# A change to a kernel

A Trainium2 kernel in raw Bass. Each change is traced through the code before it is run; then its result is given, and at the end why.

## The inputs

From the reference program:

~~~python
D_MODEL = 1024
BATCH = 1
SEQ = 512
DEPTH = 1
N_MIXERS = 2
N_META = 16
FOX_HEADS = 16
FOX_HEAD_DIM = D_MODEL // FOX_HEADS
FOX_Q_BLOCK = 128
HGRN_EXPAND = 128
HGRN_HEADS = D_MODEL // HGRN_EXPAND
HGRN_DK = HGRN_EXPAND
HGRN_DV = D_MODEL // HGRN_HEADS
HGRN_CHUNK = 64
FFN_HIDDEN = -(-8 * D_MODEL // (3 * 256)) * 256
N_FOX = (DEPTH + N_MIXERS - 1) // N_MIXERS
N_HGRN = DEPTH // N_MIXERS
EPS = 1e-6
GLA_HEADS = 4
GLA_DK = D_MODEL // 2 // GLA_HEADS
GLA_DV = D_MODEL // GLA_HEADS
GLA_GATE_RANK = 16
GLA_GATE_TAU = 16.0
GLA_CHUNK = 64
GLA_IN = 2 * GLA_HEADS * GLA_DK + GLA_HEADS * GLA_DV + GLA_GATE_RANK + GLA_HEADS * GLA_DV
MLA_HEADS = 8
MLA_NOPE = 128
MLA_ROPE = 64
MLA_V = D_MODEL // MLA_HEADS
MLA_Q_LORA = D_MODEL // 4
MLA_KV_LORA = D_MODEL // 8
MLA_IN = MLA_Q_LORA + MLA_KV_LORA + MLA_ROPE
MLA_SCALE = (MLA_NOPE + MLA_ROPE) ** -0.5
ROPE_THETA = 10000.0
Q_BLOCK = 128
MOE_GROUPS = 8
MOE_PER_GROUP = 8
MOE_EXPERTS = MOE_GROUPS * MOE_PER_GROUP
def setup_inputs(seed=0):
    out = dict(first_inputs(seed))
    for name, value in second_inputs(seed + 1).items():
        if name != "x":
            out[name + "_2"] = value
    return out
def setup_inputs(seed=0):
    import zlib
    import numpy as np
    out = dict(_drawn_inputs(seed))
    spreads = {}
    factors = {'attn_norm': 3.454, 'fox_q_norm': 5.936, 'fox_k_norm': 4.235, 'ffn_norm': 4.125}
    for name, (base, spread) in spreads.items():
        noise = np.random.default_rng([zlib.crc32(name.encode()), seed]).standard_normal(out[name].shape)
        drawn = base * np.exp(spread * noise) if base else spread * noise
        out[name] = __import__('jax').numpy.asarray(drawn.astype(out[name].dtype))
    for name, factor in factors.items():
        out[name] = (out[name] * factor).astype(out[name].dtype)
    return out
~~~

## The kernel

This version passes the check below. Parts that the changes do not touch are left out, as marked.

~~~python
from contextlib import ExitStack
import concourse.bass as bass
from concourse import mybir
F32 = mybir.dt.float32
F32R = mybir.dt.float32r
I32 = mybir.dt.int32
U32 = mybir.dt.uint32
ALU = mybir.AluOpType
ACT = mybir.ActivationFunctionType
AX = mybir.AxisListType.X
P = 128
EPS = 1e-6
NEG = -1e30
W_SLOTS = 2
CK_SLOTS = 4
# ... lines 16 to 21 left out
        self.eng, self.sem, self.n = eng, sem, 0
# ... lines 23 to 27 left out
    def link(self, ins):
        self.inc(ins)
        self.wait()
# ... lines 31 to 33 left out
def program(nc, x, meta_tokens, attn_norm, ffn_norm, final_norm, fox_w_in, fox_b_f, fox_q_norm, fox_k_norm,
            fox_w_out, ffn_w_in, ffn_w_out, attn_norm_2, ffn_norm_2, final_norm_2, gla_w_in, gla_w_gate,
            gla_b_gate, gla_out_norm, gla_w_o, moe_w_group, moe_w_expert, moe_w1, moe_w3, moe_w2, out):
    _, SEQ, D = x.shape
    META = meta_tokens.shape[0]
    T = SEQ // P
    KD = D // P
    HEADS = fox_b_f.shape[1]
    HD = D // HEADS
    HA = HD + 2
    FH = ffn_w_out.shape[1]
    FT = FH // P
    GH = 4
    GK = gla_w_gate.shape[2] // GH
    GV = gla_out_norm.shape[1]
    RANK = gla_w_gate.shape[1]
    QK = GH * GK
    CH = 64
# ... lines 52 to 65 left out
    with ExitStack() as ctx:
        def sb(name, cols, dt=F32):
            return ctx.enter_context(nc.sbuf_tensor(name, [P, cols], dt))
        def sem(name):
            return ctx.enter_context(nc.semaphore(name))
        ps = ctx.enter_context(nc.psum_tensor("ps", [P, 8 * 512], F32))
        def bank(b, n=1):
            return ps[:, b * 512:(b + n) * 512]
        def with_halves(name, cols, at, n):
            plain = sb(name, cols)
            return plain, nc.alloc_sbuf_tensor_at(name + "_halves", [P, n], F32R, offset=nc.sbuf_base - 4 * (cols - at))
        wring, wsplit = with_halves("wring", W_SLOTS * 4096 + CK_SLOTS * 1024, W_SLOTS * 4096, CK_SLOTS * 1024)
        big, bigr = with_halves("big", 16384, 0, 16384)
        xres_t = sb("xres", T * D)
        hT_t, hTr = with_halves("hT", KD * SEQ, 0, KD * SEQ)
        xn_t = sb("xn", T * D)
# ... lines 82 to 93 stand in the diff
        strict = sb("strict", P)
        ones = sb("ones", P)
        amask = sb("amask", P)
        gmask = sb("gmask", P)
        ss = sb("ss", 8)
        rstd = sb("rstd", 8)
        ssq = sb("ssq", 9 * HEADS)
        rsq = sb("rsq", 9 * HEADS)
        zf = sb("zf", 5 * HEADS)
# ... lines 103 to 107 left out
        rinv = sb("rinv", 64)
        decay = sb("decay", GH * NCH)
        ssg = sb("ssg", 3 * GH * T)
        half = sb("half", 2 * GH)
        alrT = xn_t[:, 0:SEQ]
        reset = xn_t[:, SEQ:2 * SEQ]
        xres = xres_t[:, :].rearrange("p (t d) -> p t d", t=T)
# ... lines 115 to 121 stand in the diff
        metan = big[0:META, D:2 * D]
        at = [0]
        def part(n):
            at[0] += n
            return arena[:, at[0] - n:at[0]]
        qa = [part(T * HA).rearrange("p (t d) -> p t d", t=T) for _ in range(2)]
        ka = [part(T * HA).rearrange("p (t d) -> p t d", t=T) for _ in range(2)]
        kam = [part(HA) for _ in range(2)]
        QT = [part(SEQ) for _ in range(2)]
        KT = [part(META + SEQ) for _ in range(2)]
        Pb = [part(META + SEQ) for _ in range(3)]
# ... lines 133 to 138 stand in the diff
        act_h = [bigr[:, f * SEQ:(f + 1) * SEQ] for f in range(FA)]
        act_l = [bigr[:, (FA + f) * SEQ:(FA + f + 1) * SEQ] for f in range(FA)]
        hTl_first = [bigr[:, (k // 2) * 4 * D + 3 * D + (k % 2) * SEQ:(k // 2) * 4 * D + 3 * D + (k % 2 + 1) * SEQ] for k in range(KD)]
        hTl_later = [bigr[:, 12288 + k * SEQ:12288 + (k + 1) * SEQ] for k in range(KD)]
        qT = big[:, 0:2048].rearrange("p (h s) -> p h s", h=GH)
        kT = big[:, 2048:4096].rearrange("p (h s) -> p h s", h=GH)
        gz = big[:, 4096:6144].rearrange("p (h s) -> p h s", h=GH)
# ... lines 146 to 155 left out
        s_w = [sem(f"weights_in_{i}") for i in range(W_SLOTS)]
        s_hi = sem("chunk_high_half")
        s_lo = sem("chunk_low_half")
        s_ck = sem("chunk_used")
        s_hf = sem("halves_summed")
        s_act = sem("hidden_split")
# ... lines 162 to 168 stand in the diff
        s_pool = sem("pool_self")
        s_ms = sem("mean_square_ready")
        s_pw = sem("root_taken")
        s_dve = sem("dve_self")
        s_act = sem("act_self")
        s_ss = sem("squares_summed")
        s_xn = sem("normed")
        s_tp = sem("transposed")
        s_tpA = sem("transposed_out_act")
        s_tpD = sem("transposed_out_dve")
        s_mB = sem("proj_done")
        s_eA = sem("proj_out_act")
        s_eD = sem("proj_out_dve")
        s_mg = sem("gate_proj_done")
# ... lines 183 to 186 left out
        s_rs = sem("head_rstd")
        s_hr = sem("head_roots")
# ... lines 189 to 257 left out
        W0 = fox_w_in[0].rearrange("(k p) n -> p k n", p=P)
        WO = fox_w_out[0].rearrange("(k p) n -> p k n", p=P)
        WI = ffn_w_in[0].rearrange("(k p) n -> p k n", p=P)
        W2 = ffn_w_out[0].rearrange("(k p) n -> p k n", p=P)
        WG = gla_w_in[0].rearrange("(k p) n -> p k n", p=P)
        WGO = gla_w_o[0].rearrange("(k p) n -> p k n", p=P)
        tiles, tile_at, tile_ready, tile_release = [], {}, {}, {}
        slot_count = [0] * W_SLOTS
# ... lines 266 to 272 stand in the diff
            view = wring[:, slot * 4096:slot * 4096 + k * cols].rearrange("p (k n) -> p k n", k=k)
            slot_count[slot] += 16 * len(parts)
            if release is None:
                chunk_at[name] = len(chunks)
                for c in range(k if cols == 512 else 1):
                    chunks.append((name, c) if cols == 512 else (name, None))
                    if ends is None or c < k - 1 and cols == 512:
                        n_ck[0] += 1
# ... lines 281 to 306 stand in the diff
        wo_end = len(chunks)
        n_ck[0] -= CK_SLOTS - 1
        n_out = 8
        halves = [(0, FA), (FA, FT)]
        out_tiles = {}
        for f0, f1 in halves:
# ... lines 313 to 315 left out
            for j in range(2):
                n_out += 4
                out_tiles[f0, j] = []
                for a in range(f0, f1, 8):
                    n = min(8, f1 - a)
                    add_tile(f"out{j}_{a}", 512, [(0, n, 0, W2[:, a:a + n, j * 512:(j + 1) * 512])],
                             ends=(s_mO, n_out) if a + n == f1 else None)
# ... lines 323 to 326 left out
        for name, c0, n in (("a", 2 * QK + D, 1), ("q", 0, 1), ("k", QK, 1), ("v", 2 * QK, 2), ("r", 2 * QK + D + RANK, 2)):
            for j in range(n):
# ... lines 329 to 333 left out
                cols = RANK if name == "a" else 512
                parts = [(0, KD, 0, WG[:, :, c0 + j * 512:c0 + j * 512 + cols])]
# ... lines 336 to 342 left out
        for j in range(2):
            add_tile(f"gwo{j}", 512, [(0, KD, 0, WGO[:, :, j * 512:(j + 1) * 512])],
                     ends=(s_mO, n_out + 4 * (j + 1)))
# ... lines 346 to 352 left out
        def chunk_views(c):
            name, k = chunks[c]
            src = tile_at[name] if k is None else tile_at[name][:, k, :]
            o = (c % CK_SLOTS) * 1024
            if k is None:
                n = src.shape[1] * src.shape[2]
                return (src,) + tuple(wsplit[:, o + i * 512:o + i * 512 + n].rearrange("p (k n) -> p k n", k=src.shape[1]) for i in range(2))
            return src, wsplit[:, o:o + 512], wsplit[:, o + 512:o + 1024]
        for end in (wo_end, ffn_end, len(chunks)):
            last_together(end)
# ... lines 363 to 369 stand in the diff
            if c == attn_end:
                act.wait_ge(s_mg, 2 * T)
            if c == gla_end:
                act.wait_ge(s_mr, 2 * T)
            act.copy(hi, src).then_inc(s_hi, 1)
        def low_half(pool, c):
            src, hi, lo = chunk_views(c)
            pool.wait_ge(s_hi, c + 1)
            pool.tensor_tensor(lo, src, hi, ALU.subtract).then_inc(s_lo, 1)
        F_ACT = [2 * KD - 1, 2 * KD + 5, 3 * KD + 1, 3 * KD + 5]
        F_POOL = [2 * KD + 4, 3 * KD, 3 * KD + 4]
# ... lines 381 to 385 left out
        def evacs(units, u):
            return sum(v[3] == units[u][3] for v in units[:u + 1])
# ... lines 388 to 446 left out
        sidx = sb("sidx", E_SLOTS, I32)
        @block.sync
        def _(sp):
            for t in range(T):
                sp.dma_start(xres[:, t, :], x[0, t * P:(t + 1) * P, :]).then_inc(s_x[t], 16)
            for w, (slot, dmas, release) in enumerate(tiles):
# ... lines 453 to 459 stand in the diff
                    sp.wait_ge(s_gu, last)
                for g, src in enumerate((W1, W3)):
                    sp.dma_start(w13[:, g, :, :].rearrange("p k n -> p (k n)"), src[e]).then_inc(s_e13[j], 16)
            def down_in(e, j, last=None):
                _, w2 = eslot(j)
                if last is not None:
                    sp.wait_ge(s_my, last)
                sp.dma_start(w2.rearrange("p k n -> p (k n)"), WW2[e]).then_inc(s_e2[j], 16)
# ... lines 468 to 470 left out
            sp.wait_ge(s_go, GH * T)
            sp.dma_start(rtw[:, :, 0:GROUPS], moe_w_group[0].rearrange("(k p) n -> p k n", p=P)).then_inc(s_rtw, 16)
            sp.dma_start(rtw[:, :, GROUPS:NR], moe_w_expert[0].rearrange("(k p) n -> p k n", p=P)).then_inc(s_rtw, 16)
# ... lines 474 to 476 left out
            sp.wait_ge(*tile_release["gwo0"])
            gate_up_in(2, 2)
            sp.wait_ge(*tile_release["gwo1"])
            gate_up_in(3, 3)
            sp.wait_ge(s_mO, out_done)
            gate_up_in(4, 4)
            gate_up_in(5, 5)
            sp.wait_ge(s_rt, 1)
            for e in range(2, 5):
                down_in(e, e)
            sp.wait_ge(s_hnd, 16 * T)
            sp.wait_ge(s_tab, 1)
# ... lines 489 to 494 left out
            sp.wait_ge(s_tabs, 2)
            n_over = sp.value_load(ovf_i[0:1, SPILL:SPILL + 1], min_val=0, max_val=SPILL)
            with sp.If(n_over > 0):
                with sp.Fori(0, n_over) as i:
                    sp.wait_ge(s_my, i + EXPERTS)
# ... lines 500 to 502 left out
            sp.wait_ge(s_fin, 1)
            for t in range(T):
                sp.wait_ge(s_fin, t + 1)
                sp.dma_start(out[0, t * P:(t + 1) * P, :], xres[:, t, :]).then_inc(s_out, 16)
            sp.wait_ge(s_out, 16 * T)
# ... lines 508 to 529 stand in the diff
                squared[0] += 1
                wait(act, s_ss, n - 1)
# ... lines 532 to 553 stand in the diff
                act.activation(scr[n % 2][0:rows, :], src, ACT.Square).then_inc(s_sqh, 1)
            def proj_out(tile):
                for u, (name, j, t, eng) in enumerate(unitsB):
                    if eng == "A" and (name, j) == tile:
# ... lines 558 to 590 stand in the diff
                act.wait_ge(s_qkt, 3 * h + i + 1)
                if h >= 2 and i == 0:
                    act.wait_ge(s_S, T * (h - 1))
                dst, gain, n = ((QT[h % 2][0:HA, :], qgain, SEQ), (KT[h % 2][0:HA, META:META + SEQ], kgain, SEQ),
                                (KT[h % 2][0:HA, 0:META], kgain, META))[i]
                act.activation(dst, bank(QB)[0:HA, 0:n], ACT.Copy, scale=gain[0:HA, :]).then_inc(s_qkA, 1)
# ... lines 597 to 604 left out
            def pt_out(s):
# ... lines 606 to 610 left out
                act.copy(PT[s % 2][:, P:P * (i + 2)], ps[:, PTB + P:PTB + P * (i + 2)]).then_inc(s_ptA, 1)
            act.wait_ge(s_rs, 9)
# ... lines 613 to 622 left out
            for t in range(T):
                act.wait_ge(s_eg, T + t + 1)
                act.activation(qkvg[:, t, 3 * D:], qkvg[:, t, 3 * D:], ACT.Sigmoid).then_inc(s_sig, 1)
# ... lines 626 to 652 left out
            def gla_proj_out(kind):
                for u, (name, j, t, eng) in enumerate(unitsG):
                    if name == kind:
                        act.wait_ge(s_mG, u + 1)
                        if name == "q":
                            act.activation(qT[:, t, :], bank(u % 8), ACT.Copy, scale=float(GK) ** -0.5).then_inc(s_gA, 1)
                        else:
                            act.activation(gz[:, t, :], bank(u % 8), ACT.Identity, bias=bgate[:, t:t + 1]).then_inc(s_gA, 1)
            def factors(h):
                act.wait_ge(s_gdv, 3 * h + 1)
                act.activation(tmp1, tmp1, ACT.Exp).then_inc(s_gac, 1)
                act.wait_ge(s_gac, 7 * h + 1)
                act.activation(tmp1, tmp1, ACT.Ln, bias=1.0).then_inc(s_gac, 1)
# ... lines 666 to 668 left out
                act.activation(Ex[0], D1, ACT.Exp, scale=1 / TAU).then_inc(s_gac, 1)
                act.activation(Ex[1], D1, ACT.Exp, scale=-1 / TAU).then_inc(s_gac, 1)
                act.activation(Ex[2], gg[:, h, :], ACT.Exp, scale=1 / TAU).then_inc(s_gac, 1)
                act.activation(Ex[3], D2, ACT.Exp, scale=1 / TAU).then_inc(s_gac, 1)
                act.activation(decay[:, h * NCH:(h + 1) * NCH].rearrange("p (c a) -> p c a", a=1),
                               gg[:, h, :].rearrange("p (c s) -> p c s", c=NCH)[:, :, CH - 1:CH],
                               ACT.Exp, scale=1 / TAU).then_inc(s_gac, 1)
# ... lines 676 to 683 left out
            for h in range(GH):
                act.wait_ge(s_gU, 2 * h + 1)
                act.copy(kst[:, h, :, :], bank(h).rearrange("p (t d) -> p t d", t=T)).then_inc(s_kst, 1)
# ... lines 687 to 707 left out
            act.activation(xw[:, T:2 * T], xw[:, T:2 * T], ACT.Exp).then_inc(s_rte, 1)
            def xT_out(b, j):
                act.wait_ge(s_mx1, b + 1)
                wait(act, s_gu, b - 1)
                act.copy(xeT[j % 2].rearrange("p k c -> p (k c)"), bank(j % 2)[:, 0:KD * C]).then_inc(s_mxA, 1)
# ... lines 713 to 717 left out
            def y_out(b, j):
# ... lines 719 to 721 left out
                act.copy(ye[j % 2][:, 0:512], bank(6 + j % 2)[0:C, :]).then_inc(s_myA, 1)
# ... lines 723 to 739 left out
            with act.If(n_over > 0):
                with act.Fori(0, n_over) as i:
                    act.wait_ge(s_mx1, i + (EXPERTS + 1))
                    act.copy(xeT[0].rearrange("p k c -> p (k c)"), bank(0)[:, 0:KD * C]).then_inc(s_mxA, 1)
# ... lines 744 to 748 left out
                    act.copy(ye[0][:, 0:512], bank(6)[0:C, :]).then_inc(s_myA, 1)
# ... lines 750 to 753 left out
        def _(pe):
            def transposes(n, ready, added=0):
                if added:
                    pe.wait_ge(s_res, added)
                for t in range(T):
                    pe.wait_ge(*ready(t))
                    for k in range(KD):
                        last = pe.transpose(bank(k)[:, t * P:(t + 1) * P], xn[:, t, k * P:(k + 1) * P], ident[:, :])
# ... lines 762 to 768 stand in the diff
                return pe.matmul(out, lhs[0], rhs[0], start=False, stop=stop)
            def chunk(name, k):
                c = chunk_at[name] + (k or 0)
                pe.wait_ge(s_lo, c + 1)
                return chunk_views(c)[1:]
# ... lines 774 to 813 stand in the diff
                for t in range(T):
                    o = b[:, t * H:(t + 1) * H]
                    pe.matmul(o, ones[0:META, :], zf[0:META, T * H:(T + 1) * H], start=True, stop=False)
                    for j in range(t):
                        pe.matmul(o, ones[:, :], zf[:, j * H:(j + 1) * H], start=False, stop=False)
# ... lines 819 to 840 stand in the diff
            banks_free(unitsB, s_eA, s_eD)
            NS = HEADS * T
            def qk(h, i):
                if i == 0:
                    pe.wait_ge(s_stage, h + 1)
# ... lines 846 to 883 left out
            def gate_step(s):
# ... lines 885 to 894 left out
                if k == KD - 1:
                    last.then_inc(s_mg, 1)
# ... lines 897 to 932 left out
            def out_projection(n, name):
                for j in range(2):
                    output_sums(j, [(f"{name}{j}", k, (hTh[k], hTl_later[k]), (lambda k=k: halves_ready(n, k)) if j == 0 else lambda: None)
                                    for k in range(KD)],
                                lambda: pe.wait_ge(s_tpD, KD * (n + 1) + 1) if j else None, together=j == 1)
# ... lines 938 to 995 left out
            for c in range(NCH):
                t, r = divmod(c, 2)
                rows = slice(r * CH, (r + 1) * CH)
                for h in range(GH):
# ... lines 1000 to 1005 left out
                    if r == 0:
                        if t >= 2:
                            pe.wait_ge(s_go, (t - 2) * GH + (h | 1) + 1)
                        last = pe.matmul(o, atm[:, h, t, :], gv[:, t, h * GV:(h + 1) * GV], start=(h % 2 == 0), stop=False,
                                         skip_group_check=True)
# ... lines 1011 to 1062 left out
            def A(b, j, n):
# ... lines 1064 to 1139 left out
        def _(dve):
# ... lines 1141 to 1145 left out
            def tp_out(n, gain):
                for k in range(KD):
                    dve.wait_ge(s_tpA, KD * n + k + 1)
                    lo = (hTl_later if n else hTl_first)[k]
                    if gain is not None:
                        dve.scalar_tensor_tensor(out=lo, in0=bank(k), scalar=gain[:, k:k + 1], in1=hTh[k], op0=ALU.mult,
                                                 op1=ALU.subtract).then_inc(s_tpD, 1)
                    else:
                        dve.tensor_tensor(lo, bank(k), hTh[k], ALU.subtract).then_inc(s_tpD, 1)
            def whole_hT(lows, which=range(KD)):
                for k in which:
                    dve.tensor_tensor(hT[:, k, :], hTh[k], lows[k], ALU.add).then_inc(s_hf, 1)
            def normed_tile(t, n_ss):
# ... lines 1159 to 1189 stand in the diff
                    dve.wait_ge(s_eD, evacs(unitsB, u))
                    dve.scalar_tensor_tensor(out=zt[:, :], in0=zf[:, :], scalar=-1.0, in1=zf[:, :], op0=ALU.mult, op1=ALU.min).then_inc(s_lf, 1)
                    dve.wait_ge(s_lf, 3)
                    dve.scalar_tensor_tensor(out=zf[:, :], in0=zf[:, :], scalar=0.0, in1=zt[:, :], op0=ALU.min, op1=ALU.subtract).then_inc(s_lf, 1)
                elif name == "c":
                    n = T * H
                    me.link(dve.memset(cc[:, :], 0.0))
                    dve.tensor_copy(cc[:, 0:n], b[:, 0:n])
# ... lines 1198 to 1203 stand in the diff
                        dve.tensor_reduce(ssq[0:rows, n * H:(n + 1) * H], scr[n % 2][0:rows, :].rearrange("p (h d) -> p h d", h=H),
                                          AX, ALU.add).then_inc(s_rs, 1)
                    dve.wait_ge(s_rs, 9)
                    dve.tensor_scalar(ssq[:, :], ssq[:, :], 1.0 / HD, EPS, ALU.mult, ALU.add).then_inc(s_rs, 1)
                    dve.wait_ge(s_hr, 2)
                    me.link(dve.tensor_tensor(newton, rsq[:, :], rsq[:, :], ALU.mult))
# ... lines 1210 to 1221 stand in the diff
                i = s % T
                n = META + P * (i + 1)
                dve.wait_ge(s_S, s + 1)
                me.link(dve.tensor_tensor(sbank(s, n - P, n), sbank(s, n - P, n), amask[:, :], ALU.add))
                me.link(dve.tensor_reduce(mxn[:, s:s + 1], sbank(s, 0, n), AX, ALU.max))
                dve.tensor_scalar(mxn[:, 64 + s:65 + s], mxn[:, s:s + 1], -1.0, None, ALU.mult).then_inc(s_mx, 1)
            def attn_out(s):
# ... lines 1229 to 1231 left out
                dve.tensor_scalar(xn[:, i, h * HD:(h + 1) * HD], bank(OB)[:, 0:HD], rinv[:, s:s + 1], None, ALU.mult).then_inc(s_o, 1)
            def gate_out(g):
                j, t = divmod(g, T)
                dve.wait_ge(s_mg, g + 1)
                dve.tensor_copy(qkvg[:, t, 3 * D + j * 512:3 * D + (j + 1) * 512], bank(GB)).then_inc(s_eg, 1)
# ... lines 1237 to 1250 left out
            for t in range(T):
                dve.wait_ge(s_sig, t + 1)
                dve.tensor_tensor(xn[:, t, :], xn[:, t, :], qkvg[:, t, 3 * D:], ALU.mult).then_inc(s_og, 1)
# ... lines 1254 to 1264 left out
            def norm_tile(n_ss, n_res):
                def norm(t):
                    dve.wait_ge(s_res, n_res + T + t + 1)
                    dve.wait_ge(s_ss, n_ss + t + 1)
                    rms_scale(rstd[:, t:t + 1], ss[:, t:t + 1], D)
                    dve.tensor_scalar(xn[:, t, :], xres[:, t, :], rstd[:, t:t + 1], None, ALU.mult).then_inc(s_xn, 1)
# ... lines 1271 to 1273 left out
            def hidden_values(f0, f1):
                for f in range(f0, f1):
# ... lines 1276 to 1280 left out
                    dve.tensor_tensor(act_l[f - f0], prod[f % 2], act_h[f - f0], ALU.subtract).then_inc(s_act, 1)
            def second_input(t):
                dve.wait_ge(s_row, 16)
                dve.wait_ge(s_res, 16 + T + t + 1)
                dve.wait_ge(s_ss, 10 + NORMS.index((0, t)))
# ... lines 1286 to 1296 left out
            def gla_proj_out(kind, jj):
                for u, (name, j, t, eng) in enumerate(unitsG):
# ... lines 1299 to 1302 left out
                    if name == "a":
                        dve.tensor_copy(alrT[0:RANK, :], b[0:RANK, :]).then_inc(s_gD, 1)
# ... lines 1305 to 1521 left out
            def mean_square(t):
                dve.wait_ge(s_ss, 21 + t + 1)
# ... lines 1524 to 1537 left out
        def _(pool):
# ... lines 1539 to 1561 left out
            pool.memset(ss[:, 7:8], 0.0).then_inc(s_cst, 1)
            rooted = Count(pool, s_pw)
            def root(v):
                pool.wait_ge(s_ms, rooted.n + 1)
                rooted.inc(pool.tensor_tensor(v, v, half[0:v.shape[0], 0:v.shape[1]], ALU.pow))
# ... lines 1567 to 1574 stand in the diff
            low_halves(0, attn_end)
            H = HEADS
            pool.wait_ge(s_rs, 9)
            for b in range(2):
                me.inc(pool.memset(qa[b][:, :, HD:HD + 1], 1.0))
                me.inc(pool.memset(ka[b][:, :, HD + 1:HA], 1.0))
                me.inc(pool.memset(kam[b][0:META, HD + 1:HA], 1.0))
            me.wait()
            pool.wait_ge(s_hr, 3)
# ... lines 1584 to 1588 left out
            for h in range(H):
# ... lines 1590 to 1600 left out
                pool.tensor_copy(kam[b][0:META, HD:HD + 1], ncc[0:META, T * H + h:T * H + h + 1]).then_inc(s_stage, 1)
# ... lines 1602 to 1608 left out
            pool.dma_start(gainrow[:, :], ffn_norm_2.to_broadcast([P, D])).then_inc(s_row2, 16)
            pool.wait_ge(s_tp, KD * 4 + 1)
# ... lines 1611 to 1613 left out
            ends = [ffn_end + c for c in F_POOL] + [gla_end]
            for h in range(GH):
                low_halves(ends[h - 1] if h else ffn_end + CK_SLOTS, ends[h])
                if h == 0:
                    pool.wait_ge(s_gD, evacs(unitsG, kl))
# ... lines 1619 to 1623 left out
            for t in range(T):
                pool.wait_ge(s_er, 2 * t + 2)
                v = gr[:, t, :].rearrange("p (h n) -> p h n", h=GH)
                pool.tensor_tensor(v, v, outn[:, :].unsqueeze(1).to_broadcast([P, GH, GV]), ALU.mult).then_inc(s_gr, 1)
# ... lines 1628 to 1633 left out
            pool.dma_start(gainrow[:, :], final_norm_2.rearrange("(a n) -> a n", a=1).to_broadcast([P, D])).then_inc(s_row2, 16)
            pool.wait_ge(s_tp, KD * 5 + 1)
            small = dict(base=0, allow_small_or_imprecise_dtypes=True)
# ... lines 1637 to 1726 left out
def kernel(**inputs):
# ... lines 1728 to 1733 left out
    for name in _INS:
        a = _np.ascontiguousarray(inputs[name])
        arrays[f"in_{name}_dram"] = a
        args.append(nc.dram_tensor(f"in_{name}_dram", a.shape, _mybir.dt.from_np(a.dtype), kind="ExternalInput").ap())
    args.append(nc.dram_tensor("out_0_dram", inputs["x"].shape, _mybir.dt.float32, kind="ExternalOutput").ap())
# ... lines 1739 to 1741 left out
~~~

## The check

Each version is built for the chip and then run in the instruction-level simulator with its race detector on. The run must end, and the outputs must be finite and agree with the reference within bounds. A version can fail by a data race, a semaphore race, a deadlock, NaN or inf, wrong values, a read of memory that it has not written, or a refusal by the build. The simulator fills memory that was never written with NaN and refuses most reads of bytes that still belong to an earlier tile. The race detector takes semaphore waits and drains, with what follows from them, as order. Queue order serves between TensorE's matmuls and transposes, except in the row-tile case below; on another engine it does not order a compute instruction's write after an earlier compute instruction's read, whatever the distance. It also counts as data races, when nothing orders them, two engines on one PSUM bank and 32-partition quadrant, reads included; two matmuls from different row tiles of one tiling mode into one bank and quadrant; and two Pool instructions in which different Q7 cores both read or both write the same 16 partitions, the cores being counted from each operand's start partition. A wait on an engine's compute instruction covers its earlier compute instructions. Most reads of SBUF or PSUM bytes last written under another tensor's name are refused, padding included.

## Change 1, to the kernel above

~~~diff
--- before.py
+++ after.py
@@ -82,12 +82,12 @@
         mkv = sb("mkv", 2 * D)
         arena, hTm2 = with_halves("arena", 6144, 3328, 2 * KD * META)
         gainrow = sb("gainrow", D)
-        gcols = sb("gcols", 3 * KD)
+        NGAIN = 3 * KD + GH + 2
+        gcol = sb("gcol", NGAIN)
+        gcols, bgate = gcol[:, 0:3 * KD], gcol[:, 3 * KD:3 * KD + GH]
+        qgain, kgain = gcol[:, NGAIN - 2:NGAIN - 1], gcol[:, NGAIN - 1:NGAIN]
         outn = sb("outn", GV)
-        qgain = sb("qgain", 1)
-        kgain = sb("kgain", 1)
         bf = sb("bf", HEADS)
-        bgate = sb("bgate", GH)
         wgate = sb("wgate", QK)
         ident = sb("ident", P)
         tri = sb("tri", P)
@@ -115,7 +115,7 @@
         hT = wring[:, W_SLOTS * 4096:].rearrange("p (k s) -> p k s", k=KD)
         hTh = [hTr[:, k * SEQ:(k + 1) * SEQ] for k in range(KD)]
         xn = xn_t[:, :].rearrange("p (t d) -> p t d", t=T)
-        hTm = big[:, 2 * D:2 * D + KD * META].rearrange("p (k s) -> p k s", k=KD)
+        hTm = arena[:, 3584:3584 + KD * META].rearrange("p (k s) -> p k s", k=KD)
         hTm_h, hTm_l = (hTm2[:, i * KD * META:(i + 1) * KD * META].rearrange("p (k s) -> p k s", k=KD) for i in range(2))
         qkvg = big[:, :].rearrange("p (t n) -> p t n", t=T)
         metax = big[0:META, 0:D]
@@ -133,6 +133,8 @@
         PT = [part(5 * P) for _ in range(2)]
         scr = [arena[:, 4096:5120], arena[:, 5120:6144]]
         newton = arena[:, 4096:4096 + 9 * HEADS]
+        gain_rows = arena[0:NGAIN, 0:P]
+        fT = arena[0:HEADS, 1536:1536 + SEQ]
         sg = [arena[:, 0:512], arena[:, 512:1024]]
         prod = [arena[:, 1024:1536], arena[:, 1536:2048]]
         FA = FT // 4 * 2 + 2
@@ -162,7 +164,11 @@
         s_x = [sem(f"x_in_{t}") for t in range(T)]
         s_meta = sem("meta_in")
         s_small = sem("small_in")
-        s_gain = sem("first_gain_in")
+        s_first = sem("first_weights_in")
+        s_gz = sem("gain_rows_zeroed")
+        s_gin = sem("gain_rows_in")
+        s_gT = sem("gain_rows_transposed")
+        s_gain = sem("gain_columns_ready")
         s_row = sem("gainrow_in")
         s_row2 = sem("later_gainrow_in")
         s_cst = sem("constants_made")
@@ -266,7 +272,7 @@
         chunks, chunk_at = [], {}
         released = []
         n_ck = [0]
-        def add_tile(name, cols, parts, release=None, ends=None):
+        def add_tile(name, cols, parts, release=None, ends=None, hold=None):
             w = len(tiles)
             slot = w % W_SLOTS
             k = max(a + n for a, n, _, _ in parts)
@@ -281,26 +287,28 @@
                         released.append((s_ck, n_ck[0]))
                     else:
                         released.append(ends)
-                release = (s_lo, len(chunks))
+                release = hold or (s_lo, len(chunks))
             tiles.append((slot, [(view[:, a:a + n, c:c + s.shape[2]], s) for a, n, c, s in parts], release))
             tile_at[name], tile_ready[name], tile_release[name] = view, (s_w[slot], slot_count[slot]), release
         unitsB = []
-        for name, c0, n in (("k", D, 2), ("q", 0, 2), ("f", 4 * D, 1), ("v", 2 * D, 2), ("g", 3 * D, 2)):
-            for j in range(n):
-                if name == "f":
-                    unitsB.append((name, j, 0, "D"))
-                elif name == "v" and j == 1:
-                    unitsB.append(("c", 0, 0, "D"))
-                if name != "f":
-                    for t in range(T + (name in "kv")):
-                        if name != "g":
-                            unitsB.append((name, j, t, "AD"[t % 2]))
-                cols = HEADS if name == "f" else 512
-                parts = [(0, KD, 0, W0[:, :, c0 + j * 512:c0 + j * 512 + cols])]
-                if name == "g":
-                    add_tile(f"{name}{j}", cols, parts, release=(s_mg, T * (j + 1)))
-                else:
-                    add_tile(f"{name}{j}", cols, parts, ends=(s_mB, len(unitsB)))
+        for name, j in (("k", 0), ("f", 0), ("k", 1), ("q", 0), ("q", 1), ("v", 0), ("v", 1), ("g", 0), ("g", 1)):
+            c0 = {"q": 0, "k": D, "v": 2 * D, "g": 3 * D, "f": 4 * D}[name] + j * 512
+            cols = HEADS if name == "f" else 512
+            parts = [(0, KD, 0, W0[:, :, c0:c0 + cols])]
+            if name == "f":
+                unitsB += [("f", 0, 0, "D"), ("ft", 0, 0, "D")]
+                add_tile("f0", cols, parts, ends=(s_mB, len(unitsB) - 1))
+            elif name == "g":
+                add_tile(f"{name}{j}", cols, parts, release=(s_mg, T * (j + 1)))
+            else:
+                unitsB += [(name, j, t, "AD"[t % 2]) for t in range(T)]
+                ends = (s_mB, len(unitsB))
+                if name in "kv":
+                    unitsB.append((name, j, T, "A"))
+                add_tile(f"{name}{j}", cols, parts, ends=ends, hold=(s_mB, len(unitsB)) if name in "kv" else None)
+            if (name, j) == ("k", 1):
+                unitsB.append(("c", 0, 0, "D"))
+        first_of = {v[:2]: u for u, v in reversed(list(enumerate(unitsB)))}
         attn_end = len(chunks)
         for j in range(2):
             add_tile(f"wo{j}", 512, [(0, KD, 0, WO[:, :, j * 512:(j + 1) * 512])], ends=(s_mO, 4 * (j + 1)))
@@ -363,7 +371,9 @@
         def high_half(act, c):
             name, k = chunks[c]
             src, hi, _ = chunk_views(c)
-            if c == chunk_at[name]:
+            if c == 0:
+                act.wait_ge(s_first, 16)
+            elif c == 4 or c == chunk_at[name] and name != "k0":
                 act.wait_ge(*tile_ready[name])
             if c >= CK_SLOTS:
                 act.wait_ge(*released[c - CK_SLOTS])
@@ -453,7 +463,16 @@
                 if w >= W_SLOTS:
                     sp.wait_ge(*tiles[w - W_SLOTS][2])
                 for dst, src in dmas:
-                    sp.dma_start(dst, src).then_inc(s_w[slot], 16)
+                    if w == 0:
+                        for k in range(0, KD, 4):
+                            sp.dma_start(dst[:, k:k + 4, :], src[:, k:k + 4, :]).then_inc(s_w[slot] if k else s_first, 16)
+                    else:
+                        sp.dma_start(dst, src).then_inc(s_w[slot], 16)
+                if w == W_SLOTS - 1:
+                    sp.dma_start(bf[:, :], fox_b_f.to_broadcast([P, HEADS])).then_inc(s_small, 16)
+                    sp.dma_start(outn[:, :], gla_out_norm.to_broadcast([P, GV])).then_inc(s_small, 16)
+                    sp.dma_start(wgate[0:RANK, :], gla_w_gate[0]).then_inc(s_small, 16)
+                    sp.dma_start(gainrow[:, :], final_norm.rearrange("(a n) -> a n", a=1).to_broadcast([P, D])).then_inc(s_row, 16)
             def gate_up_in(e, j, last=None):
                 w13, _ = eslot(j)
                 if last is not None:
@@ -508,22 +527,16 @@
         @block.scalar
         def _(act):
             me = Count(act, s_act)
-            small = [
-                (gcols[:, KD:2 * KD], ffn_norm[0].rearrange("(k p) -> p k", p=P)),
-                (gcols[:, 2 * KD:3 * KD], attn_norm_2[0].rearrange("(k p) -> p k", p=P)),
-                (qgain[0:HD, :], fox_q_norm.rearrange("a p -> p a")),
-                (kgain[0:HD, :], fox_k_norm.rearrange("a p -> p a")),
-                (bgate[:, :], gla_b_gate[0].rearrange("(k p) -> p k", p=P)),
-                (bf[:, :], fox_b_f.to_broadcast([P, HEADS])),
-                (outn[:, :], gla_out_norm.to_broadcast([P, GV])),
-                (wgate[0:RANK, :], gla_w_gate[0]),
-            ]
             act.dma_start(metax, meta_tokens).then_inc(s_meta, 16)
-            with nc.allow_non_contiguous_dma("small gains, once"):
-                act.dma_start(gcols[:, 0:KD], attn_norm[0].rearrange("(k p) -> p k", p=P)).then_inc(s_gain, 16)
-                for dst, src in small:
-                    act.dma_start(dst, src).then_inc(s_small, 16)
-            act.dma_start(gainrow[:, :], final_norm.rearrange("(a n) -> a n", a=1).to_broadcast([P, D])).then_inc(s_row, 16)
+            act.wait_ge(s_gz, 1)
+            rows = 0
+            for v, n in ((attn_norm, KD), (ffn_norm, KD), (attn_norm_2, KD), (gla_b_gate, GH)):
+                act.dma_start(gain_rows[rows:rows + n, :], v[0].rearrange("(k p) -> k p", p=P)).then_inc(s_gin, 16)
+                rows += n
+            act.dma_start(gain_rows[rows:rows + 1, 0:HD], fox_q_norm).then_inc(s_gin, 16)
+            act.dma_start(gain_rows[rows + 1:rows + 2, 0:HD], fox_k_norm).then_inc(s_gin, 16)
+            act.wait_ge(s_gz, 2)
+            me.link(act.activation(scr[1][0:1, 0:1], zf[0:1, 0:1], ACT.Square))
             squared = [0]
             def squares(n, t, src, rows=P):
                 n = squared[0]
@@ -532,22 +545,23 @@
                 act.activation(scr[n % 2][0:rows, :], src, ACT.Square, accum_out=ss[0:rows, t:t + 1]).then_inc(s_ss, 1)
             def tp_out(n, gain):
                 for k in range(KD) if n < 5 else range(0, KD, 2):
-                    act.wait_ge(s_tp, KD * n + (n > 0) + k + 1)
+                    if n == 0 and k in (4, 6):
+                        high_half(act, k // 2)
+                    act.wait_ge(s_tp, KD * n + 1 + k + 1)
                     act.activation(hTh[k] if n < 5 else hT[:, k, :], bank(k), ACT.Copy,
                                    scale=gain[:, k:k + 1] if gain is not None else 1.0).then_inc(s_tpA, 1)
             def high_halves(first, end, before):
                 for c in range(first, end):
                     before(c)
                     high_half(act, c)
+            act.wait_ge(s_meta, 16)
+            squares(0, T, metax, META)
             for t in range(T):
                 act.wait_ge(s_x[t], 16)
                 squares(0, t, xres[:, t, :])
-            act.wait_ge(s_meta, 16)
-            squares(0, T, metax, META)
-            high_halves(0, CK_SLOTS, lambda c: None)
-            act.wait_ge(s_gain, 16)
+            high_halves(0, 2, lambda c: None)
+            act.wait_ge(s_gain, 2)
             tp_out(0, gcols[:, 0:KD])
-            act.wait_ge(s_small, 16 * len(small))
             def headsq(n, src, rows=P):
                 if n >= 2:
                     act.wait_ge(s_rs, n - 1)
@@ -558,33 +572,36 @@
                         act.wait_ge(s_mB, u + 1)
                         o = {"q": 0, "k": D, "v": 2 * D}[name] + j * 512
                         if t == T:
-                            act.copy(mkv[0:META, o - D:o - D + 512], bank(u % 8)[0:META, :]).then_inc(s_eA, 1)
+                            for g in range(4):
+                                last = act.copy(mkv[0:META, o - D + g * P:o - D + (g + 1) * P], bank(u % 8)[32 * g:32 * g + META, 0:P])
+                            last.then_inc(s_eA, 1)
                         else:
                             act.copy(qkvg[:, t, o:o + 512], bank(u % 8)).then_inc(s_eA, 1)
-            q_end = chunk_at["f0"] - 1
+            v_at = chunk_at["v0"]
             def before_chunk(c):
                 for tile in (("k", 0), ("k", 1), ("q", 0), ("q", 1), ("v", 0)):
                     if chunk_at[f"{tile[0]}{tile[1]}"] + KD - 1 + CK_SLOTS == c:
                         proj_out(tile)
-                n = c - (q_end + CK_SLOTS + 1)
-                if n == 1:
+                if c == chunk_at["k1"] + KD - 1:
                     act.wait_ge(s_lf, 1)
                     act.activation(zt[:, :], zt[:, :], ACT.Exp).then_inc(s_lf, 1)
                     act.wait_ge(s_lf, 2)
                     act.activation(zt[:, :], zt[:, :], ACT.Ln, bias=1.0).then_inc(s_lf, 1)
+                n = c - (v_at + CK_SLOTS)
                 if n == 0:
-                    act.wait_ge(s_eA, sum(v[3] == "A" and v[0] in "qk" for v in unitsB))
-                    act.wait_ge(s_eD, sum(v[3] == "D" and v[0] in "qk" for v in unitsB))
-                n = c - (q_end + CK_SLOTS + 4)
+                    act.wait_ge(s_eA, evacs(unitsB, first_of["q", 1] + 2))
+                    act.wait_ge(s_eD, evacs(unitsB, first_of["q", 1] + 3))
                 if 0 <= n < 2 * T:
                     headsq(n, qkvg[:, n % T, n // T * D:(n // T + 1) * D])
                 elif n == 2 * T:
                     headsq(n, mkv[0:META, 0:D], META)
+                if c == attn_end - 1:
+                    act.wait_ge(s_rs, 10)
+                    act.activation(rsq[:, :], ssq[:, :], ACT.Ln).then_inc(s_hr, 1)
+                    act.wait_ge(s_hr, 1)
+                    act.activation(rsq[:, :], rsq[:, :], ACT.Exp, scale=-0.5).then_inc(s_hr, 1)
             high_halves(CK_SLOTS, attn_end, before_chunk)
-            act.wait_ge(s_rs, 10)
-            act.activation(rsq[:, :], ssq[:, :], ACT.Ln).then_inc(s_hr, 1)
-            act.wait_ge(s_hr, 1)
-            act.activation(rsq[:, :], rsq[:, :], ACT.Exp, scale=-0.5).then_inc(s_hr, 1)
+            act.wait_ge(s_small, 16 * 3)
             proj_out(("v", 1))
             NS = HEADS * T
             def qk_out(h, i):
@@ -762,7 +779,7 @@
                         if t == T - 1:
                             last.then_inc(s_tp, 1)
             def halves_ready(n, k):
-                pe.wait_ge(s_tpD, KD * n + (n > 0) + min(KD, k + 4) if n else KD + 1)
+                pe.wait_ge(s_tpD, KD * n + 1 + min(KD, k + 4 if n else k + 1))
             def three(out, lhs, rhs, start, stop):
                 pe.matmul(out, lhs[1], rhs[0], start=start, stop=False)
                 pe.matmul(out, lhs[0], rhs[1], start=False, stop=False)
@@ -774,40 +791,67 @@
             def cut(halves, a, b):
                 return tuple(v[:, a:b] for v in halves)
             pe.wait_ge(s_cst, 1)
-            transposes(0, lambda t: (s_xn, t + 1))
-            pe.wait_ge(s_xn, T + 1)
+            pe.wait_ge(s_gin, 16 * 6)
+            pe.transpose(bank(6)[:, 0:NGAIN], gain_rows, ident[0:NGAIN, 0:NGAIN]).then_inc(s_gT, 1)
+            pe.wait_ge(s_xn, 1)
+            for k in range(KD):
+                last = pe.transpose(bank(7)[:, k * META:(k + 1) * META], metan[:, k * P:(k + 1) * P], ident[0:META, 0:META])
+            last.then_inc(s_tp, 1)
             pe.wait_ge(s_tpD, 1)
-            for k in range(KD):
-                last = pe.transpose(bank(0)[:, k * META:(k + 1) * META], metan[:, k * P:(k + 1) * P], ident[0:META, 0:META])
-            last.then_inc(s_tp, 1)
+            transposes(0, lambda t: (s_xn, t + 2))
             def free(units, u, sA, sD):
                 if u >= 8:
                     v = u - 8
                     pe.wait_ge(sA if units[v][3] == "A" else sD, evacs(units, v))
             def project(units, first, name, j, n, hTl, moving, sA, sD, done):
-                mine = [u for u, v in enumerate(units) if v[:2] == (name, j)]
+                mine = [u for u, v in enumerate(units) if v[:2] == (name, j) and v[2] < T]
                 tile = ("g" if n else "") + f"{name}{j}"
                 for k in range(KD):
                     w = chunk(tile, k)
-                    if first:
-                        halves_ready(n, k)
                     for u in mine:
                         t = units[u][2]
+                        if first and (k == 0 or t == 0):
+                            halves_ready(0, max(k, t))
                         if k == 0:
                             free(units, u, sA, sD)
-                        x = ((hTh[k][:, t * P:(t + 1) * P], hTl[k][:, t * P:(t + 1) * P]) if t < T else
-                             (hTm_h[:, k, :], hTm_l[:, k, :]))
                         if moving:
-                            last = three(bank(u % 8)[0:P if t < T else META, :], x, w, k == 0, k == KD - 1)
+                            last = three(bank(u % 8), (hTh[k][:, t * P:(t + 1) * P], hTl[k][:, t * P:(t + 1) * P]), w, k == 0, k == KD - 1)
                         else:
                             last = three(bank(u % 8), cut(w, t * P, (t + 1) * P), (hTh[k], hTl[k]), k == 0, k == KD - 1)
                         if k == KD - 1:
                             last.then_inc(done, 1)
                     if k < KD - 1:
                         last.then_inc(s_ck, 1)
+                    if (tile, k) == ("k1", 1):
+                        forget_by_token()
+            def meta_rows(name, j):
+                u = first_of[name, j] + T
+                free(unitsB, u, s_eA, s_eD)
+                for k in range(KD):
+                    for g in range(4):
+                        last = pe.matmul(bank(u % 8)[32 * g:32 * g + META, 0:P], hTm[:, k, :], tile_at[f"{name}{j}"][:, k, g * P:(g + 1) * P],
+                                         start=(k == 0), stop=(k == KD - 1), skip_group_check=True)
+                last.then_inc(s_mB, 1)
+            def forget_by_head():
+                u = first_of["f", 0]
+                w = chunk("f0", None)
+                free(unitsB, u, s_eA, s_eD)
+                free(unitsB, u + 1, s_eA, s_eD)
+                for k in range(KD):
+                    three(bank((u + 1) % 8)[0:META, T * HEADS:(T + 1) * HEADS], (hTm_h[:, k, :], hTm_l[:, k, :]),
+                          tuple(v[:, k, :] for v in w), k == 0, k == KD - 1)
+                for k in range(KD):
+                    last = three(bank(u % 8)[0:HEADS, :], tuple(v[:, k, :] for v in w), (hTh[k], hTl_first[k]), k == 0, k == KD - 1)
+                last.then_inc(s_mB, 1)
+            def forget_by_token():
+                u = first_of["ft", 0]
+                pe.wait_ge(s_eD, evacs(unitsB, u - 1))
+                for t in range(T):
+                    last = pe.transpose(bank(u % 8)[:, t * HEADS:(t + 1) * HEADS], fT[:, t * P:(t + 1) * P], ident[0:HEADS, 0:HEADS])
+                last.then_inc(s_mB, 1)
             def cumulated():
                 pe.wait_ge(s_lf, 4)
-                u = [v[0] for v in unitsB].index("c")
+                u = first_of["c", 0]
                 free(unitsB, u, s_eA, s_eD)
                 b = bank(u % 8)
                 H = HEADS
@@ -819,22 +863,15 @@
                     pe.matmul(o, tri[:, :], zf[:, t * H:(t + 1) * H], start=False, stop=True)
                 pe.matmul(b[0:META, T * H:(T + 1) * H], tri[0:META, 0:META], zf[0:META, T * H:(T + 1) * H],
                           start=True, stop=True).then_inc(s_mB, 1)
-            for name, j in (("k", 0), ("k", 1), ("q", 0), ("q", 1), ("f", 0), ("v", 0), ("c", 0), ("v", 1)):
+            for name, j in (("k", 0), ("f", 0), ("k", 1), ("c", 0), ("q", 0), ("q", 1), ("v", 0), ("v", 1)):
                 if name == "c":
                     cumulated()
-                    continue
-                if name != "f":
+                elif name == "f":
+                    forget_by_head()
+                else:
                     project(unitsB, (name, j) == ("k", 0), name, j, 0, hTl_first, True, s_eA, s_eD, s_mB)
-                    continue
-                u = [v[0] for v in unitsB].index("f")
-                w = chunk("f0", None)
-                free(unitsB, u, s_eA, s_eD)
-                for t in range(T + 1):
-                    for k in range(KD):
-                        x = (hTh[k][:, t * P:(t + 1) * P], hTl_first[k][:, t * P:(t + 1) * P]) if t < T else (hTm_h[:, k, :], hTm_l[:, k, :])
-                        last = three(bank(u % 8)[0:P if t < T else META, t * HEADS:(t + 1) * HEADS], x,
-                                     tuple(v[:, k, :] for v in w), k == 0, k == KD - 1)
-                last.then_inc(s_mB, 1)
+                    if name in "kv":
+                        meta_rows(name, j)
             def banks_free(units, sA, sD):
                 pe.wait_ge(sA, sum(v[3] == "A" for v in units))
                 pe.wait_ge(sD, sum(v[3] == "D" for v in units))
@@ -1159,31 +1196,34 @@
                 dve.wait_ge(s_ss, n_ss)
                 rms_scale(rstd[:, t:t + 1], ss[:, t:t + 1], D)
                 dve.tensor_scalar(xn[:, t, :], xres[:, t, :], rstd[:, t:t + 1], None, ALU.mult).then_inc(s_xn, 1)
-            for t in range(T):
-                normed_tile(t, t + 1)
-            dve.wait_ge(s_ss, T + 1)
+            dve.memset(gain_rows, 1.0).then_inc(s_gz, 1)
+            dve.memset(zf[:, :], 0.0).then_inc(s_gz, 1)
+            me.link(dve.memset(ssq[:, :], 1.0))
+            dve.wait_ge(s_ss, 1)
             rms_scale(rstd[0:META, T:T + 1], ss[0:META, T:T + 1], D)
             dve.tensor_scalar(metan, metax, rstd[0:META, T:T + 1], None, ALU.mult).then_inc(s_xn, 1)
-            dve.wait_ge(s_gain, 16)
-            tp_out(0, gcols[:, 0:KD])
-            dve.wait_ge(s_tp, KD + 1)
-            me.link(dve.tensor_tensor(hTm, bank(0)[:, 0:KD * META].rearrange("p (k s) -> p k s", k=KD),
+            dve.wait_ge(s_gT, 1)
+            dve.tensor_copy(gcol[:, :], bank(6)[:, 0:NGAIN]).then_inc(s_gain, 1)
+            dve.wait_ge(s_gain, 1)
+            dve.tensor_scalar(qgain[0:HD, :], qgain[0:HD, :], float(HD) ** -0.5, None, ALU.mult).then_inc(s_gain, 1)
+            dve.wait_ge(s_tp, 1)
+            me.link(dve.tensor_tensor(hTm, bank(7)[:, 0:KD * META].rearrange("p (k s) -> p k s", k=KD),
                                       gcols[:, 0:KD].unsqueeze(2).to_broadcast([P, KD, META]), ALU.mult))
             me.link(dve.tensor_copy(hTm_h, hTm))
             dve.tensor_tensor(hTm_l, hTm, hTm_h, ALU.subtract).then_inc(s_tpD, 1)
+            for t in range(T):
+                normed_tile(t, t + 2)
+            tp_out(0, gcols[:, 0:KD])
             H = HEADS
-            me.link(dve.memset(zf[:, :], 0.0))
-            me.link(dve.memset(ssq[:, :], 1.0))
-            dve.wait_ge(s_small, 16 * 8)
-            me.link(dve.memset(qgain[HD:P, :], 1.0))
-            me.link(dve.memset(kgain[HD:P, :], 1.0))
-            me.link(dve.tensor_scalar(qgain[0:HD, :], qgain[0:HD, :], float(HD) ** -0.5, None, ALU.mult))
             for u, (name, j, t, eng) in enumerate(unitsB):
                 if eng != "D":
                     continue
                 dve.wait_ge(s_mB, u + 1)
                 b = bank(u % 8)
                 if name == "f":
+                    dve.tensor_copy(fT, b[0:H, :]).then_inc(s_eD, 1)
+                elif name == "ft":
+                    dve.wait_ge(s_small, 16 * 3)
                     dve.tensor_tensor(zf[0:META, T * H:], b[0:META, T * H:(T + 1) * H], bf[0:META, :], ALU.add)
                     dve.tensor_tensor(zf[:, 0:T * H].rearrange("p (t h) -> p t h", t=T), b[:, 0:T * H].rearrange("p (t h) -> p t h", t=T),
                                       bf[:, :].unsqueeze(1).to_broadcast([P, T, H]), ALU.add).then_inc(s_eD, 1)
@@ -1198,6 +1238,10 @@
                     dve.tensor_copy(cc[0:META, n:], b[0:META, n:n + H]).then_inc(s_eD, 1)
                     dve.wait_ge(s_eD, evacs(unitsB, u))
                     dve.tensor_scalar(ncc[:, :], cc[:, :], -1.0, None, ALU.mult).then_inc(s_c, 1)
+                else:
+                    o = {"q": 0, "k": D, "v": 2 * D}[name] + j * 512
+                    dve.tensor_copy(qkvg[:, t, o:o + 512], b).then_inc(s_eD, 1)
+                if (name, j, t) == ("q", 1, T - 1):
                     for n in range(9):
                         rows = P if n < 8 else META
                         dve.wait_ge(s_sqh, n + 1)
@@ -1210,12 +1254,6 @@
                     me.link(dve.tensor_tensor(newton, newton, ssq[:, :], ALU.mult))
                     me.link(dve.tensor_scalar(newton, newton, -0.5, 1.5, ALU.mult, ALU.add))
                     dve.tensor_tensor(rsq[:, :], rsq[:, :], newton, ALU.mult).then_inc(s_hr, 1)
-                else:
-                    o = {"q": 0, "k": D, "v": 2 * D}[name] + j * 512
-                    if t == T:
-                        dve.tensor_copy(mkv[0:META, o - D:o - D + 512], b[0:META, :]).then_inc(s_eD, 1)
-                    else:
-                        dve.tensor_copy(qkvg[:, t, o:o + 512], b).then_inc(s_eD, 1)
             NS = HEADS * T
             dve.wait_ge(s_cst, 1)
             def rowmax(s):
@@ -1567,8 +1605,8 @@
             def row_roots():
                 for t in range(T):
                     root(rstd[:, t:t + 1])
+            root(rstd[0:META, T:T + 1])
             row_roots()
-            root(rstd[0:META, T:T + 1])
             def low_halves(first, end):
                 for c in range(first, end):
                     low_half(pool, c)
~~~

### Trace

1. The hunks in order.
 - Gains move into one `gcol` of NGAIN = 24+4+2 = 30 columns.
 - `hTm` moves from big to arena 3584..3711.
 - New views: `gain_rows` (arena rows 0..29, columns 0..127) and `fT` (arena rows 0..15, columns 1536..2047).
 - New semaphores: `s_first`, `s_gz`, `s_gin`, `s_gT`. `s_gain` changes meaning.
 - `add_tile` gets `hold`, and the tile order becomes k0, f0, k1, q0, q1, v0, v1, g0, g1.
 - `high_half` waits change, the first weight DMA is split, and small loads move to sync.
 - The ACT start loads gain rows and runs a warm-up Square. The meta row is squared first, and chunks 2 and 3 are cut inside `tp_out`.
 - The meta copy takes four pieces, and head squares and roots move.
 - PE gets gain and meta transposes, `meta_rows`, `forget_by_head` and `forget_by_token`.
 - DVE and Pool are reordered to match.

2. Units. k0 is u0-3, meta u4; f u5; ft u6; k1 u7-10, meta u11; c u12; q0 u13-16; q1 u17-20; v0 u21-24, meta u25; v1 u26-29, meta u30. PE increments `s_mB` as k0, meta, f, then ft inside k1 after k=1, then k1 at k=7, meta, c, and so on. This is index order. `ends` for k0 is 4 and its hold is 5; f0 ends at 6; k1 ends at 11 with hold 12. All match `u + 1`.

3. Gains. DVE `memset(gain_rows, 1.0)` increments `s_gz`. ACT waits 1, then issues six DMAs (8+8+8+4+1+1 = 30 rows). PE waits `16 * 6`, the full total, and transposes into bank 6. DVE waits `s_gT` 1 and copies 30 columns. Rows 64..127 of the q and k gains: who sets them to 1 now? The memset does, since those DMAs fill only 0:HD. The 1/sqrt(HD) scaling waits `s_gain` 1, and ACT waits 2. All of `gcol` is written before any read.

4. Warm-up. ACT reads zf after `s_gz` 2 and writes scr[1], linked. Meta square n=0 uses scr[0]; tile squares follow. `s_ss` 1 is meta, and `normed_tile(t, t + 2)` fits. Pool roots meta first, the same order as DVE's `rms_scale`.

5. Banks 6 and 7 before the big transposes. PE waits `s_tpD` 1, which follows DVE's reads of banks 6 and 7, so `transposes(0, ...)` may overwrite both. Its readiness is `s_xn` t+2, meta having taken 1. `s_tp` becomes 1 for meta, then 2..9; ACT waits `KD * n + 1 + k + 1`, giving 2 for k=0 and 9 for k=7. DVE adds 8 to `s_tpD`, total 9 as before, so later counts stand.

6. Does k0 write a bank still being read? At k=0, t=0 it waits `s_tpD` 2 (bank 0 read by DVE, itself after ACT); t=3 waits 5 (bank 3). At k=4, t=0 it waits 6, and at k=7, 9. Banks 4, 5, 6 and 7 follow that. Every bank is drained first.

7. `halves_ready(0, ...)` ignores n. Does the GLA call use `first`? That call is left out. Tile "a" precedes its 512-column tiles and needs every k of hT, but the wait itself is unseen, so nothing rests on it. The name test "k1" does not match "gk1".

8. Chunks. k0 is 0..7, f0 8, k1 9..16, q0 17..24, q1 25..32, v0 33..40, v1 41..48; attn_end is 49. c=0 waits `s_first` 16, covering k 0..3; c=4 waits `s_w[0]` 16, raised by the second half only. Chunks 2 and 3 lie in the first half. f0 adds nothing to `n_ck`, and `forget_by_head` increments no `s_ck`. The counts agree.

9. Slot reuse. `meta_rows` reads raw weights in wring. k1 overwrites slot 0 after (s_mB, 5), q1 after 12, g0 after 26, g1 after 31, each after its meta matmuls. q0 overwrites f0 after (s_lo, 9), f0 being read only by ACT and Pool. The raw read is ordered through `s_lo` back to the DMA waits.

10. Deadlock near k1. PE u8 waits for ACT's evacuation of u0 at c=11. Chunks 9 and 10 need releases 5 and 6, both k0 counts, and k1's load needs only `s_mB` 5. DVE in ft waits `s_lf` 3, which ACT gives at c=16. ACT reaches 16 through chunks up to 15, needing release 11, which PE gives without DVE: u8..u10 reuse the banks of u0..u2, already freed. `forget_by_token` waits `s_eD` 3 (u1, u3, f), reached earlier. The chain moves.

11. Deadlock near v1. DVE stays after u20 until `s_hr` 2, with v0's D units u22 and u24 pending. PE needs u22 only at meta u30. ACT gives the roots before cutting chunk 48, needing `s_rs` 10; the nine head squares run at c=37..45. c=44 needs `s_mB` 25, whose last bank, u24's, needed u16. u26 and u28 need u18 and u20, evacuated before DVE blocks; u29 needs u21, done at c=44. No cycle forms.

12. `meta_rows`. Outputs are rows 32g..32g+15, columns 0..127 of one bank. The Trainium skill's PSUM page says `first_mm` clears per bank and quadrant, so four open groups in four quadrants do not disturb one another. K is 128 for all, hence no distinct row tiles. Starts 0/32/64/96 are legal column tiles. ACT reads only the written rows, and the last copy's increment covers the first three.

13. Forget gate. Bank 5 takes [16,512] with f as stationary. Bank 6 takes meta in columns 64..79, then transposes in 0..63. Does the transpose's start lose meta's values? Only bits are cleared, and meta's group has finished. DVE writes `fT` before `s_eD` 3, and reads bank 6 after `s_mB` 7 and `s_small` 48 (three DMAs).

14. Head squares at c=37 wait for u19 and u20; those counts cover mkv's k writes u4 and u11 and every q and k tile. Since `s_sqh` and `s_rs` keep their order, nine reductions match nine squares.

15. Arena aliases. `hTm` (3584..3711) is clear of its halves (3328..3583) and scr (4096 up). It overlaps Pb[0] (3268..3795), written after scores, which PE issues after meta u30. Pool's qa memsets over `gain_rows` wait `s_rs` 9, past `s_gT`. QT over `fT` waits for later PE work. PE reads `hTm` under the arena name DVE wrote.

16. No fault is found. The riskiest new access is PE's raw read of wring in `meta_rows`, closed by `hold=(s_mB, len(unitsB))`; next is DVE's long wait in the q1 branch, closed by ACT's roots at `c == attn_end - 1`. What remains is the unprinted GLA call and builder limits on the column-tiled fp32 matmuls. The forecast is a pass.

Verdict before the run: it passes the check (chance of passing: 80 in 100).

### Result

The version failed with a data race.

~~~text
RaceCondition: Single-core race (core 0)
READ(big_halves_50) without proper synchronization with prior op WRITE(big_halves_50) which is DVE instruction #463, but this READ is only synchronized with DVE instructions through #461.
Prior Instruction I-9032 : DVE TensorTensor wait:S[dve_self]>=209 out=[dt.float32r@big_halves_50_set+10752:[[16384, 128], [1, 512]]] in=[dt.float32@arena_set+1536:[[6144, 128], [1, 512]], dt.float32r@big_halves_50_set+4608:[[16384, 128], [1, 512]]] op=AluOpType.subtract  update:S[act_self]++1
Current Instruction I-5207 :  PE Matmult wait:S[act_self]>=10 out=[dt.float32@ps_set:[[4096, 128], [1, 512]]] in=[dt.float32r@wring_halves_49_set+2048:[[4096, 128], [1, 512]], dt.float32r@big_halves_50_set+10752:[[16384, 128], [1, 128]]] start_tensor_calc=False stop_tensor_calc=False tile_size=(128, 128) tile_position=(0, 0) 
~~~

## Trying a fix

PE's matmul waits `act_self` >= 10 and reads `bigr` column 10752, which is `act_l[9]` (21 * 512, with FA = 12). DVE #463, the subtract that writes it, increments that same semaphore. `s_act = sem("hidden_split")` is overwritten by `s_act = sem("act_self")`, so the hidden values and ACT's `me = Count(act, s_act)` share one count. The change's warm-up `me.link(act.activation(scr[1]...))` adds one to it. Ten is then reached by that link and nine subtracts, `act_l[0]` to `act_l[8]`. A repair must keep the two counts apart. Giving `act_self` its own name does so, keeps the warm-up ordered before the later Square into `scr[1]`, and alters no wait's number, unlike adding one to PE's waits.

~~~diff
--- before.py
+++ after.py
@@ -177,5 +177,5 @@
         s_pw = sem("root_taken")
         s_dve = sem("dve_self")
-        s_act = sem("act_self")
+        s_aself = sem("act_self")
         s_ss = sem("squares_summed")
         s_xn = sem("normed")
@@ -527,5 +527,5 @@
         @block.scalar
         def _(act):
-            me = Count(act, s_act)
+            me = Count(act, s_aself)
             act.dma_start(metax, meta_tokens).then_inc(s_meta, 16)
             act.wait_ge(s_gz, 1)
~~~

With the rename, `s_act` stays `hidden_split`, raised by DVE's subtracts, so PE's wait for 10 again covers `act_l[9]`. The warm-up link counts on `act_self` alone. Both semaphores were already allocated, so their total stays the same. The risks are a left-out use of `s_act` that means the ACT count, and a later fault in the parts after the feed-forward, such as the GLA call of `project` with `halves_ready(0, ...)`. A pass is likely. Chance of passing: 84 in 100.

The patched version passed the check.

The pass, in the simulator and not on a chip, confirms that the rename cures the fault: the hidden-value count no longer includes the warm-up, which keeps its own wait. Nothing of the change is given up and no further wait is added. The try's "A repair must keep the two counts apart" is too strict: since the warm-up always comes before the subtracts, raising by one every absolute wait on their count would also cover them. Renaming the `hidden_split` binding instead would also reach PE's wait, which stands in left-out lines. The run met no fault in the GLA call, but did not test that hunk alone.

## Why change 1 failed

The deciding rule is arithmetic from the code: a wait covers a producer only if the total cannot be reached without it. Before the change no printed ACT line raised `me` before this stage. Some ACT lines are left out, but the message fits a count that was the number of subtracts alone; that protected the read. A chip is exposed too, since its engines synchronise only through semaphores and PE may read stale low halves.

The trace in hindsight. Step 4 went wrong: "Warm-up. ACT reads zf after `s_gz` 2 and writes scr[1], linked." It checked the buffers and took the link as harmless, without asking which semaphore it raises and who else counts on that one. Both bindings of `s_act`, the end of `hidden_values` and `me = Count(act, s_act)` are printed. The PE wait itself is left out, but a consumer of a per-tile counter was to be suspected.

Step 1 listed the new semaphores and the changed `s_gain`, but not the old `s_act` that gained a producer, so it never entered the trace. Step 16's "No fault is found" fell with it. The `meta_rows` and v1 steps it ranked riskiest were not what the message names, and the patched version keeps those lines. Step 11 also miscounts, without harm: at c=44 `proj_out(("v", 0))` takes the meta unit u25 too, so ACT needs `s_mB` 26, not 25, and u25's bank needed u17, which ACT evacuates at c=36.

To carry over. When a change adds a self-link or increment on an existing counter, resolve the Python name to its last binding and list every other instruction that raises it and every absolute wait on it. One extra early increment can let each later absolute wait whose number is not raised pass one producer too soon.
